# A change to a kernel

A Trainium2 kernel in raw Bass. Each change is traced through the code before it is run; then its result is given, and at the end why.

## The inputs

From the reference program:

~~~python
D_MODEL = 1024
BATCH = 1
SEQ = 256
DEPTH = 2
GRID_W = 64
CTX_LEN = 256
EPS = 1e-6
ROPE_THETA = 10000.0
F32 = jnp.float32
A_HEADS = 4
A_QK_DIM = 64
A_V_DIM = 2 * A_QK_DIM
A_WIDTH = A_HEADS * A_V_DIM
A_PROJ = 2 * (A_HEADS * 2 * A_QK_DIM) + A_WIDTH
Q_BLOCK = 128
B_HEADS = 8
B_HEAD = 64
B_WIDTH = B_HEADS * B_HEAD
B_DECAY_LORA = 64
B_AAA_LORA = 64
B_GATE_LORA = 128
B_GN_EPS = 64e-5
B_PROJ = 3 * B_WIDTH + B_DECAY_LORA + B_AAA_LORA + B_GATE_LORA
C_HEADS = 8
C_HEAD = 64
C_WIDTH = C_HEADS * C_HEAD
C_GROUPS = 2
C_REP = C_HEADS // C_GROUPS
C_STATE = 128
C_CONV = 5
C_CHUNK = 128
C_CONV_DIM = C_WIDTH + 2 * C_GROUPS * C_STATE
C_PROJ = C_WIDTH + C_CONV_DIM + 2 * C_HEADS
D_HEADS = 4
D_KEY = 64
D_VAL = 128
D_WIDTH = D_HEADS * D_VAL
D_GATE_LORA = 16
D_GATE_TAU = 16.0
D_CHUNK = 64
D_PROJ = 2 * D_HEADS * D_KEY + 2 * D_WIDTH + D_GATE_LORA
MLP_HIDDEN = 4 * D_MODEL
EVEN_IN = A_PROJ + B_PROJ
ODD_IN = C_PROJ + D_PROJ
MIX_WIDTH = A_WIDTH + B_WIDTH
def setup_inputs(seed=0):
    out = dict(first_inputs(seed))
    for name, value in second_inputs(seed + 1).items():
        if name != "x":
            out[name + "_2"] = value
    return out
def setup_inputs(seed=0):
    import zlib
    import numpy as np
    out = dict(_drawn_inputs(seed))
    spreads = {}
    factors = {'l0_norm1': 3.296,
     'l0_lam_q1': 4.634,
     'l0_lam_q2': 64.0,
     'l0_lam_k2': 4.171,
     'l0_subln': 10.654,
     'l0_w2_f': 8.0,
     'l0_w2_b': 8.0,
     'l0_a0': 8.0,
     'l0_k_k': 10.434,
     'l0_k_a': 3.922,
     'l0_lnx_w': 7.284,
     'l0_lnx_b': 43.844,
     'l1_conv_b': 6.772,
     'l1_d_skip': 200.0,
     'l1_ssm_norm': 28.752,
     'l1_gk_b_f': 8.0,
     'l1_gk_b_b': 8.0,
     'l1_gla_norm': 43.996,
     'sink_2': 8.0,
     'l0_norm2': 3.631,
     'l1_norm2': 5.185,
     'l1_dt_bias_f': 26.616,
     'l1_dt_bias_b': 29.624,
     'l1_a_log_b': 26.816,
     'l1_a_log_f': 8.0}
    for name, (base, spread) in spreads.items():
        noise = np.random.default_rng([zlib.crc32(name.encode()), seed]).standard_normal(out[name].shape)
        drawn = base * np.exp(spread * noise) if base else spread * noise
        out[name] = __import__('jax').numpy.asarray(drawn.astype(out[name].dtype))
    for name, factor in factors.items():
        out[name] = (out[name] * factor).astype(out[name].dtype)
    return out
~~~

## The kernel

This version passes the check below. Parts that the changes do not touch are left out, as marked.

~~~python
from contextlib import ExitStack
import numpy as np
import concourse.bass as bass
from concourse import mybir
F32 = mybir.dt.float32
F32R = mybir.dt.float32r
I32 = mybir.dt.int32
ALU = mybir.AluOpType
ACT = mybir.ActivationFunctionType
LOG_EXP = "natural_log_exp_and_others"
AX_X = mybir.AxisListType.X
P = 128
D = 1024
KT = D // P
LAT = 256
TOK = 512
CH = 128
NCH = TOK // CH
# ... lines 19 to 26 left out
C_IDENT, C_ONES, C_BLK, C_LE, C_GE = (P * n for n in range(5))
C_EPS = 5 * P
EPSILONS = (EPS, 1e-5, 64e-5)
C_FOLD = C_EPS + 4
MOD_BATCH = 10
C_OVER = C_FOLD + 2 * MOD_BATCH
# ... lines 33 to 48 left out
def first_constants():
    j, i = np.arange(P)[:, None], np.arange(P)[None, :]
    out = np.zeros((P, N_CONST), np.float32)
    out[:, C_IDENT:C_IDENT + P] = j == i
# ... lines 53 to 61 left out
    for lv in range(N_LEVELS + 1):
        b = 1 << lv
        low = (j // (2 * b) == i // (2 * b)) & ((j // b) % 2 == 1) & ((i // b) % 2 == 0)
        high = (j // (2 * b) == i // (2 * b)) & ((j // b) % 2 == 0) & ((i // b) % 2 == 1)
        for d, (of_inv, of_inv_t) in enumerate(((low, high), (high, low))):
# ... lines 67 to 69 left out
            else:
                for q in range(2):
                    at = C_FIRST + HALF * (2 * d + q)
                    mine, other = slice(HALF * q, HALF * q + HALF), slice(HALF * (1 - q), HALF * (1 - q) + HALF)
# ... lines 74 to 89 left out
    for r in range(P):
        if r % 32 < 2 * MOD_BATCH:
            out[r, C_FOLD + r % 32] = 1.0
# ... lines 93 to 137 left out
        self.net, self.nc, self.name, self.sems = net, net.nc, name, []
# ... lines 139 to 155 left out
        for first, last in zip(firsts, lasts):
# ... lines 157 to 159 left out
        self.net.cleared = self.sems
# ... lines 161 to 195 left out
def deep(w, parts):
    view = w.rearrange("(t k) (n m) -> n k t m", k=P, m=SW)
    depth = len(parts)
    ends = [0, *(int(n) for n in np.cumsum(parts))]
    across = SLOTS // depth
    return Weights(D // SW // across, 0,
                   lambda i, s: view[across * i + s // depth, :, ends[s % depth]:ends[s % depth + 1], :],
                   tuple(parts) * across, depth)
class Net:
    def __init__(self, nc, ctx, ins, out):
        self.nc, self.ins, self.out, self.cleared = nc, ins, out, []
        self.log_exp_loaded = False
        self.places, self.at = {}, -(-nc.sbuf_base // 32) * 32
        def sb(name, shape):
            self.places[name] = self.at
            tensor = nc.alloc_sbuf_tensor_at(name, shape, F32, offset=self.at)
            self.at += -(-4 * int(np.prod(shape[1:])) // 32) * 32
            return tensor
        self.XT = sb("XT", [P, KT, TOK])
        self.HT = sb("HT", [P, KT, TOK])
        self.PT = sb("PT", [P, 32, TOK])
        self.OT = sb("OT", [P, KT, TOK])
        self.RING = sb("RING", [P, SLOTS, KT * SW])
        self.CONST = sb("CONST", [P, N_CONST])
        self.PAR = sb("PAR", [P, 3 * P])
        self.MOD = sb("MOD", [P, 2 * 48, 2])
        self.AFF = sb("AFF", [P, 2 * 2, KT, 2])
        self.DER = sb("DER", [P, 40])
# ... lines 224 to 230 stand in the diff
        self.SINKROW = sb("SINKROW", [P, 16])
        self.LAMROW = sb("LAMROW", [P, 4, 64])
        self.LAM = sb("LAM", [P, 4])
        self.SC = sb("SC", [P, 9240])
        self.COND = sb("COND", [P, KT, 32 + 2 * (MOD_BATCH - 1)])
        self.HR, self.OR = (self.rounded(name, [P, KT, TOK]) for name in ("HT", "OT"))
# ... lines 237 to 240 left out
        self.ps = [ctx.enter_context(nc.psum_tensor(f"bank{b}", [P, 512], F32)) for b in range(8)]
        self.ring_loaded = [ctx.enter_context(nc.semaphore(f"ring{s}_loaded")) for s in range(SLOTS)]
        self.ring_base = [0] * SLOTS
        self.smalls_in = ctx.enter_context(nc.semaphore("smalls_in"))
    def rounded(self, name, shape):
        return self.nc.alloc_sbuf_tensor_at(name + "_rounded", shape, F32R, offset=self.places[name])
    def const(self, at, width=P):
        return self.CONST[:, at:at + width]
# ... lines 249 to 280 left out
class Operand:
    def __init__(self, high, low, whole=None):
        self.high, self.low, self.whole = high, low, whole
    def tiles(self):
        return self.whole.shape[1]
def three_passes(net, bank, s, m, kt, x, at, n, start, stop):
    high, low = net.high(s, m)[:, kt, :], net.low(s, kt, m)
    x_high, x_low = x.high[:, at, 0:n], x.low[:, at, 0:n]
    net.nc.tensor.matmul(bank[:, 0:n], high, x_high, start=start, stop=False)
    net.nc.tensor.matmul(bank[:, 0:n], high, x_low, start=False, stop=False)
    return net.nc.tensor.matmul(bank[:, 0:n], low, x_high, start=False, stop=stop)
def keep_busy(net, bank, count):
    for _ in range(count):
        net.nc.tensor.matmul(bank[:, 0:2 * P], net.const(C_ONES), net.const(C_IDENT, 2 * P), start=True, stop=True)
class Modulation:
    FIRST, HOSTED, ALL = 8, 16, 48
    def __init__(self, net, ctx):
        self.net, self.nc = net, net.nc
        self.summed, self.copied, self.folded = (ctx.enter_context(net.nc.semaphore(f"mod_{what}"))
                                                 for what in ("summed", "copied", "folded"))
        self.views = [net.ins[f"l{n}_mod_w"].rearrange("(t k) (n m) -> n k t m", k=P, m=SW) for n in range(2)]
# ... lines 302 to 329 left out
    def add(self, pe, n):
# ... lines 331 to 335 left out
        for i in range(2):
            for j in range(4):
                kt, group = 4 * i + j, slice(32 * j, 32 * j + 32)
# ... lines 339 to 347 left out
    def fold(self, pe, b):
        pe.wait_ge(self.copied, self.count(b))
        count = 2 * len(self.batches[b])
        for m in range(2):
            last = self.nc.tensor.matmul(self.batch_columns[:, b, m, 0:count], self.rows[:, P * m:P * m + P],
                                         self.net.const(C_FOLD, count), start=True, stop=True)
# ... lines 354 to 378 left out
        net, gain, at = self.net, COL[f"l{layer}_norm{half + 1}"], 48 * layer + 24 * half + 8
# ... lines 380 to 382 left out
class Part:
    def __init__(self, net, st, name, w, x, before=None, parted=False, banks=8):
        self.net, self.w, self.x, self.before, self.parted, self.banks = net, w, x, before, parted, banks
# ... lines 386 to 405 left out
        net, s, count = self.net, self.w.place(q), self.w.kts[q % SLOTS]
# ... lines 407 to 414 left out
    def low(self, dve, q, m):
        net, s, count = self.net, self.w.place(q), self.w.kts[q % SLOTS]
        whole, low = (net.ring_half(ring, s, m, count) for ring in (net.RING, net.RINGR))
        dve.wait_ge(self.high_ready, 2 * q + m + 1)
        net.nc.vector.tensor_tensor(low, whole, net.high4(s, m)[:, 0:count, :].bitcast(F32),
                                    ALU.subtract).then_inc(self.split_ready, 1)
# ... lines 421 to 428 left out
    def passes(self, q, m, kt, tokens, start=None, stop=None):
        net, s, depth, bank = self.net, self.w.place(q), self.w.depth, self.bank(q, m, tokens)
# ... lines 431 to 434 left out
        high, low = net.high4(s, m)[:, kt, :], net.low(s, kt, m)
        x_high, x_low = self.x.high[:, at, tokens], self.x.low[:, at, tokens]
        net.nc.tensor.matmul(bank[:, tokens], high, x_high, start=start, stop=False)
        net.nc.tensor.matmul(bank[:, tokens], high, x_low, start=False, stop=False)
        return net.nc.tensor.matmul(bank[:, tokens], low, x_high, start=False, stop=stop)
    def half(self, pe, q, m, tokens, wait=None):
        self.ready(pe, q, m)
        for kt in range(self.w.kts[q % SLOTS]):
# ... lines 443 to 446 left out
class Lead:
    TOKENS = (slice(0, LAT), slice(LAT, TOK))
    def __init__(self, net, st, layer, half):
        self.net, self.layer, self.half = net, layer, half
# ... lines 451 to 455 left out
        self.sums, self.square = net.LORA[:, 0, :], net.LORA[:, 1, :]
# ... lines 457 to 478 left out
        net, link = self.net, Chain(act, self.act_own)
# ... lines 480 to 492 left out
        net, tokens = self.net, self.TOKENS[j]
# ... lines 494 to 496 left out
    def low(self, dve, t, j):
        net, tokens = self.net, self.TOKENS[j]
        dve.wait_ge(self.high_ready, KT * j + t + 1)
        net.nc.vector.scalar_tensor_tensor(net.HR[:, t, tokens], net.HT[:, t, tokens], self.shift(t, j),
                                           net.OR[:, t, tokens].bitcast(F32), ALU.add,
                                           ALU.subtract).then_inc(self.split_ready, 1)
# ... lines 503 to 511 left out
def first_mlp_stage(net, w_out, w_ups, w_downs, w_in, in_order, in_widths):
# ... lines 513 to 517 left out
    everything = slice(0, TOK)
    lats, rest = Lead.TOKENS
    with Stage(net, "first_mlp") as st:
# ... lines 521 to 525 left out
        odd = Part(net, st, "in1", w_in, normed, down1, banks=4)
        run = [mixed, up0, down0, up1, down1, odd]
# ... lines 528 to 531 left out
        first_whole = min(q for q in range(odd.total) if in_widths(q // SLOTS, q % SLOTS) == TOK)
        own, inputs = st.sem("dve_own"), OddInputs(net, st, odd)
# ... lines 534 to 542 left out
        def _(pe):
# ... lines 544 to 603 left out
            first_two(odd, last_norm, False)
            for q in range(2, odd.total):
                for m in range(2):
                    odd.half(pe, q, m, slice(0, in_widths(q // SLOTS, q % SLOTS)),
# ... lines 608 to 612 left out
        def _(act):
# ... lines 614 to 624 left out
            for n, (part, q) in enumerate(slots):
                if part is not odd or q:
                    highs(n + 2)
                if part is odd:
                    inputs.on_act(act, q)
                if part in (up0, up1, odd):
                    for m in range(2):
                        act.wait_ge(part.used, 2 * q + m + 1)
                        if part is odd:
# ... lines 634 to 644 left out
        def _(dve):
# ... lines 646 to 656 left out
            def last_tiles(part, gate, lead):
# ... lines 658 to 666 left out
                else:
                    lead.apply(dve, 0, {2: lambda: rest_of(0), 4: lambda: rest_of(1)})
                    lows(len(slots) - odd.total + 2)
                lead.apply(dve, 1)
            mixed.low(dve, 0, 0)
            for t in range(KT):
                dve.wait_ge(operand_high, t + 1)
                nc.vector.tensor_tensor(mixed.x.low[:, t], mixed.x.whole[:, t], mixed.x.high[:, t].bitcast(F32),
                                        ALU.subtract).then_inc(operand_split, 1)
            mixed.low(dve, 0, 1)
            lows(1)
            for n, (part, q) in enumerate(slots):
                if part is not odd or q:
# ... lines 680 to 687 left out
                elif part in (up0, up1):
                    for m in range(2):
# ... lines 690 to 693 left out
                        nc.vector.tensor_tensor(low, whole, top.bitcast(F32),
                                                ALU.subtract).then_inc(hidden_split[part], 1)
# ... lines 696 to 709 left out
                elif part is odd:
                    inputs.on_dve(dve, link, q)
class OddInputs:
    def __init__(self, net, st, odd):
        self.net, self.odd, self.ssd, self.gla = net, odd, SsdMemory(net), GlaMemory(net)
        (self.w_high, self.w_split, self.down_raw, self.down_copied, self.dt_raw, self.abs_ready, self.e_ready,
         self.la_ready, self.cum_summed, self.cum_ready, self.gate_raw, self.gate_abs, self.gate_low,
         self.log_ready, self.convolved, self.gate_own) = (
            st.sem(f"odd_{what}") for what in (
# ... lines 719 to 728 stand in the diff
        self.bias = lambda d, t: net.par("l1_gk_b_f" if d == 0 else "l1_gk_b_b", t)
        whole = [net.PT[:, 30, :], net.PT[:, 31, :], net.SC[:, 8192:8704], net.SC[:, 8704:9216]]
        self.sums = ([v.rearrange("p (s m) -> p s m", m=LAT) for v in whole] +
                     [net.PT[:, t:t + n, LAT:TOK] for t, n in ((20, 2), (22, 2), (10, 1), (11, 1))])
        self.order = (6, 7, 0, 1, 2, 3, 4, 5)
        self.chain = Chain(net.nc.scalar, self.gate_own)
# ... lines 735 to 753 stand in the diff
            pe.wait_ge(self.la_ready, 1)
            cum = self.cum.rearrange("p (c n) -> p c n", n=16)
            for d, tri in enumerate((C_LE, C_GE)):
                nc.tensor.matmul(cum[:, :, 8 * d:8 * d + 8], net.const(tri), ssd.la[:, :, 8 * d:8 * d + 8], start=True,
                                 stop=True)
            nc.tensor.matmul(self.tot, net.const(C_ONES), ssd.la.rearrange("p c h -> p (c h)"), start=True,
                             stop=True).then_inc(self.cum_summed, 1)
            pe.wait_ge(self.gate_abs, 2)
            pe.wait_ge(self.gate_low, 2)
            self.gate(pe, 1, 0)
    def between(self, pe, q):
        if q == 6:
            self.gate(pe, 0, 1)
# ... lines 767 to 773 stand in the diff
        for t in range(2):
            act.wait_ge(self.gate_raw, 2 * d + t + 1)
            act.activation(gate[:, t, :], self.gate_bank(t), ACT.Abs, bias=self.bias(d, t)).then_inc(self.gate_abs, 1)
        act.wait_ge(self.gate_abs, 2 * d + 2)
        self.chain(act.activation(gate, gate, ACT.Exp, scale=-1.0))
        act.activation(gate, gate, ACT.Ln, bias=1.0).then_inc(self.log_ready, 1)
# ... lines 780 to 790 stand in the diff
            act.activation(ssd.e, ssd.e, ACT.Exp, scale=-1.0).then_inc(self.e_ready, 1)
            self.logs(act, 0)
        elif q == 8:
            self.logs(act, 1)
        elif q == 10:
            act.wait_ge(self.cum_ready, 1)
# ... lines 797 to 804 left out
    def convolve(self, dve, link, t):
        net, width = self.net, self.ssd.widths[t]
# ... lines 807 to 810 left out
        dve.wait_ge(self.odd.taken, 2 * slot + half + 1)
        link(dve.tensor_scalar(acc, x, tap(2), None, ALU.mult))
        for k in (0, 1, 3, 4):
            o = k - 2
            to, of = slice(max(0, -o), LAT - max(0, o)), slice(max(0, o), LAT - max(0, -o))
            step = dve.scalar_tensor_tensor(acc[:, :, to], x[:, :, of], tap(k), acc[:, :, to], ALU.mult, ALU.add)
            step.then_inc(self.convolved, 1) if k == 4 else link(step)
    def lows(self, dve, link, d):
        low = self.gla.low
        for t in range(2):
            dve.wait_ge(self.gate_raw, 2 * d + t + 1)
            dve.wait_ge(self.gate_abs, 2 * d + t + 1)
            dve.tensor_scalar(low[:, t, :], self.gate_bank(t), self.bias(d, t), 0.0, ALU.add,
                              ALU.min).then_inc(self.gate_low, 1)
        dve.wait_ge(self.gate_low, 2 * d + 2)
    def sum_logs(self, dve, link, d):
        low, cum = self.gla.low, self.gla.cum[:, d]
        dve.wait_ge(self.log_ready, d + 1)
        link(dve.tensor_tensor(low, low, cum.rearrange("p t c m -> p t (c m)"), ALU.subtract))
        for t in range(2):
            for c in range(NCH):
                into, of = cum[:, t, c, :], low[:, t, CH * c:CH * c + CH]
                if d:
                    into, of = into[:, ::-1], of[:, ::-1]
                last = dve.tensor_tensor_scan(into, self.net.const(C_ONES), of, 0.0, ALU.mult, ALU.add)
        link(last)
    def on_dve(self, dve, link, q):
        net, ssd = self.net, self.ssd
# ... lines 839 to 848 stand in the diff
            self.convolve(dve, link, 0)
            self.convolve(dve, link, 1)
        elif q == 6:
            dve.wait_ge(self.dt_raw, 1)
            raw = self.raw.rearrange("p (c h) -> p c h", h=16)
            link(dve.tensor_tensor(ssd.x, raw, per_head(net.HEADROW[:, 0:16]), ALU.add))
# ... lines 855 to 863 left out
            for odd in (13, 11, 9, 7, 5, 3):
                link(dve.scalar_tensor_tensor(ssd.poly, ssd.poly, 1.0 / odd, ssd.s2, ALU.add, ALU.mult))
# ... lines 866 to 874 left out
        elif q == 8:
# ... lines 876 to 878 left out
            dve.tensor_tensor(ssd.to_end, ssd.tot, ssd.cum, ALU.subtract).then_inc(self.cum_ready, 1)
# ... lines 880 to 884 left out
class Renewal:
    def __init__(self, net, st, name, y_gains, gains, y=None):
        self.net, self.y, self.y_gains, self.gains = net, y, y_gains, gains
# ... lines 888 to 892 left out
        self.sums, self.sums_2 = net.G2[:, 0:LAT], net.G2[:, LAT:2 * LAT]
        self.last_squares = [self.sums_2, net.WDG[:, :, :].rearrange("p t m -> p (t m)")]
        self.squares = [net.PT[:, 24 + t, 0:LAT] for t in range(KT)]
        self.scratch = net.LORA[:, 1, 0:LAT]
        self.r1, self.r2 = net.SC[:, 8192:8448], net.SC[:, 8448:8704]
    def add_first_squares(self, pool, link, part):
        of = self.y or self.x
# ... lines 900 to 928 left out
    def renew(self, dve, link, between={}):
# ... lines 930 to 935 left out
        def low(t):
            dve.wait_ge(self.high_ready, t + 1)
            vector.scalar_tensor_tensor(self.net.HR[:, t, 0:LAT], x[t], self.gains[t],
                                        self.net.OR[:, t, 0:LAT].bitcast(F32), ALU.mult,
                                        ALU.subtract).then_inc(self.split_ready, 1)
# ... lines 941 to 973 left out
class Recall:
    def __init__(self, net, st):
        self.net = net
# ... lines 977 to 980 left out
        self.raw, self.sums = net.HT[:, :, LAT:TOK], net.G2[:, LAT:2 * LAT]
    def load(self, sp):
        for a in range(2):
            sp.dma_start(self.rows[:, 4 * a:4 * a + 4, :],
                         self.net.ins["mem_2"][0, P * a:P * a + P, :].rearrange("p (t m) -> p t m", m=LAT)
                         ).then_inc(self.rows_in, 16)
    def turn(self, pe, f):
# ... lines 988 to 991 left out
        for a in range(2):
            last = self.net.nc.tensor.transpose(self.net.ps[6 + f % 2][:, P * a:P * a + P],
                                                self.rows[:, 4 * a + f // 2, P * (f % 2):P * (f % 2) + P],
                                                self.net.const(C_IDENT))
        last.then_inc(self.turned, 1)
    def copy(self, act, f):
        act.wait_ge(self.turned, f + 1)
        act.activation(self.raw[:, f, :], self.net.ps[6 + f % 2][:, 0:LAT], ACT.Copy).then_inc(self.copied, 1)
    def square(self, act, f):
# ... lines 1001 to 1003 left out
        act.activation(self.rows[:, f, :], self.raw[:, f, :], ACT.Square).then_inc(self.squared, 1)
# ... lines 1005 to 1018 left out
        into = SecondMemory(self.net).memory_root
        act.wait_ge(self.summed, 1)
        link(act.activation(into, self.net.ps[7][:, 0:LAT], ACT.Ln, scale=1.0 / D, bias=self.net.eps(EPS)))
        act.activation(into, into, ACT.Exp, scale=-0.5).then_inc(self.root_ready, 1)
class RecallSplit:
    def __init__(self, net, st, layer):
        self.net, self.mem = net, SecondMemory(net)
# ... lines 1026 to 1030 left out
    def low(self, dve, t):
        dve.wait_ge(self.high_ready, t + 1)
        self.net.nc.vector.scalar_tensor_tensor(self.net.OR[:, t, LAT:TOK], self.mem.memory[:, t, :], self.gains[t],
                                                self.net.XR[:, t, LAT:TOK].bitcast(F32), ALU.mult,
                                                ALU.subtract).then_inc(self.split_ready, 1)
class SecondInput(Part):
    def __init__(self, net, st, name, w, x, memory, before):
        super().__init__(net, st, name, w, x, before, banks=6)
# ... lines 1039 to 1041 left out
    def products(self, pe, renewal, recall_split):
        lats = slice(0, LAT)
# ... lines 1044 to 1064 left out
        net = self.net
# ... lines 1066 to 1071 left out
def rows_side_by_side(pe, part, q, split_ready, order=range(KT), slots=2):
    for n, kt in enumerate(order):
        pe.wait_ge(split_ready, n + 1)
        for s in range(slots):
            for m in range(2):
                if n == 0:
                    part.ready(pe, q + s, m)
                step = part.passes(q + s, m, kt, slice(0, LAT), n == 0, n == KT - 1)
# ... lines 1080 to 1083 left out
    into = net.XT[:, tile, 0:LAT]
# ... lines 1085 to 1099 left out
def second_mlp_stage(net, w_out, w_up, w_down, w_in, following):
# ... lines 1101 to 1103 left out
    lats, rest = slice(0, LAT), slice(LAT, TOK)
    gains = lambda name, layer: [net.par(name, KT * layer + t) for t in range(KT)]
    with Stage(net, "second_mlp") as st:
# ... lines 1107 to 1110 left out
        down = Part(net, st, "down1", w_down, hidden, up, banks=6)
        inward = SecondInput(net, st, "second_in0", w_in, normed, Operand(XR[:, :, rest], OR[:, :, rest]), down)
        run = [mixed, up, down, inward]
# ... lines 1114 to 1122 left out
        at_up, at_down, at_in = mixed.total, mixed.total + up.total, mixed.total + up.total + down.total
        @st.sync
        def _(sp):
            sp.dma_start(mem.turn.bitcast(I32), net.ins["positions_2"][0].partition_broadcast(P)).then_inc(where_in, 16)
            sp.dma_start(net.CONST[:, C_OVER:C_OVER + N_CONST2], net.ins["const_2"]).then_inc(const_in, 16)
# ... lines 1128 to 1131 left out
        def _(pool):
# ... lines 1133 to 1135 left out
            renewal.add_first_squares(pool, link, down)
            renewal.add_second_squares(pool, link)
        @st.tensor
        def _(pe):
# ... lines 1140 to 1152 left out
            for q in range(down.total):
                for m in range(2):
                    down.half(pe, q, m, lats, (hidden_split, KT * q + 1) if q < down.w.depth and m == 0 else None)
            inward.products(pe, renewal, recall_split)
        @st.scalar
        def _(act):
# ... lines 1159 to 1166 left out
            for n, (part, q) in enumerate(runner.slots):
# ... lines 1168 to 1177 left out
                if n == at_in - 1:
                    for k in range(2):
                        act.wait_ge(down.taken, down.tiles - 1 + k)
# ... lines 1181 to 1205 left out
                if part is down and q < 4:
# ... lines 1207 to 1211 left out
        def _(dve):
# ... lines 1213 to 1233 left out
            for t in range(KT):
                dve.wait_ge(operand_high, t + 1)
                nc.vector.tensor_tensor(mixed.x.low[:, t], mixed.x.whole[:, t], mixed.x.high[:, t].bitcast(F32),
                                        ALU.subtract).then_inc(operand_split, 1)
            mixed.low(dve, 0, 1)
            runner.lows(dve, 1)
            for n, (part, q) in enumerate(runner.slots):
# ... lines 1241 to 1244 left out
                for m in range(2):
# ... lines 1246 to 1248 left out
                    elif part is up:
# ... lines 1250 to 1253 left out
                        nc.vector.tensor_tensor(low, whole, top.bitcast(F32), ALU.subtract).then_inc(hidden_split, 1)
                    elif part is down and q % part.w.depth == part.w.depth - 1:
# ... lines 1256 to 1271 left out
                if part is down and q < 4:
# ... lines 1273 to 1276 left out
class LatentLead:
    def __init__(self, net, st, layer, half):
        self.net, self.layer, self.half = net, layer, half
# ... lines 1280 to 1283 left out
        self.sums = net.G2[:, 0:LAT]
        self.last_squares = [net.G2[:, LAT:2 * LAT], net.WDG[:, :, :].rearrange("p t m -> p (t m)")]
        self.scratch = net.LORA[:, 1, 0:LAT]
# ... lines 1287 to 1322 left out
    def apply(self, dve):
        net, vector = self.net, self.net.nc.vector
# ... lines 1325 to 1329 left out
        for t in range(KT):
# ... lines 1331 to 1333 left out
            vector.scalar_tensor_tensor(net.HR[:, t, 0:LAT], net.HT[:, t, 0:LAT], self.shift(t),
                                        net.OR[:, t, 0:LAT].bitcast(F32), ALU.add,
                                        ALU.subtract).then_inc(self.split_ready, 1)
class SecondMixers:
    def __init__(self, net, st, layer, squares):
        self.net, self.nc, self.mem, self.layer, self.squares = net, net.nc, SecondMemory(net), layer, squares
# ... lines 1340 to 1381 left out
        net, nc, mem = self.net, self.nc, self.mem
# ... lines 1383 to 1476 left out
        net, mem = self.net, self.mem
# ... lines 1478 to 1540 left out
    def on_dve(self, dve, link, weights):
        net, nc, mem = self.net, self.nc, self.mem
# ... lines 1543 to 1557 left out
        def maxima(u):
            sink, most = self.heads[u][3], mem.stat[:, u, 0:2]
            dve.wait_ge(self.scored, u // 2 + 1)
            if self.has_sink(u):
                if u >= 4:
                    dve.wait_ge(self.turned, u - 3)
                both = mem.prob[:, u % 4].rearrange("p q k -> p (q k)")
# ... lines 1565 to 1617 left out
class LastRows:
    def __init__(self, net, st, down, gains):
        self.net, self.down, self.gains = net, down, gains
# ... lines 1621 to 1626 left out
        self.sums = net.G2[:, 0:LAT]
        self.last_squares = [net.G2[:, LAT:2 * LAT], net.WDG[:, :, :].rearrange("p t m -> p (t m)")]
# ... lines 1629 to 1632 left out
        last = [(down.first_bank + t) % down.banks for t in (KT - 2, KT - 1)]
# ... lines 1634 to 1638 left out
    def turn_x(self, pe, n):
# ... lines 1640 to 1642 left out
        for t in range(4):
            step = self.net.nc.tensor.transpose(self.x_bank[:, P * t:P * t + P],
                                                self.net.XT[:, 4 * h + t, P * a:P * a + P], self.net.const(C_IDENT))
# ... lines 1646 to 1649 left out
    def take(self, act, t, bank):
        if t < KT - 2:
            act.activation(self.squares[t], bank, ACT.Square).then_inc(self.squared, 1)
            act.activation(self.y[t], bank, ACT.Copy, scale=self.gains[t]).then_inc(self.down.taken, 1)
# ... lines 1654 to 1672 left out
        of = self.last_squares[n - 1] if n else self.sums
# ... lines 1674 to 1679 left out
    def turn(self, pe, t):
        for a in range(2):
            step = self.net.nc.tensor.transpose(self.banks[t // 4][a][:, P * (t % 4):P * (t % 4) + P],
                                                self.y[t][:, P * a:P * a + P], self.net.const(C_IDENT))
        if t % 4 == 3:
            step.then_inc(self.turned, 1)
    def on_pe(self, pe):
        pe.wait_ge(self.down.taken, KT - 2)
# ... lines 1688 to 1707 left out
        into = self.piece(self.rows, 0, 1)
# ... lines 1709 to 1723 left out
def second_layer_stage(net, layer, w_out, w_ffn_in, w_ffn_out, w_in, following):
# ... lines 1725 to 1727 left out
    lats, rest = slice(0, LAT), slice(LAT, TOK)
    gains = lambda name, n: [net.par(name, KT * n + t) for t in range(KT)]
    last = layer == 1
# ... lines 1731 to 1733 left out
    group_roots = [net.SC[:, 8192:8448], net.SC[:, 8448:8704], net.WDG[:, :, :].rearrange("p t m -> p (t m)")]
    group_banks = [net.ps[0][:, lats], net.ps[1][:, lats], net.ps[6][:, lats]]
    with Stage(net, f"second_layer{layer}") as st:
# ... lines 1737 to 1740 left out
        down = Part(net, st, "ffn_out", w_ffn_out, hidden, gates, banks=6)
        run = [out, gates, down]
        if not last:
            inward = SecondInput(net, st, "second_in", w_in, normed, Operand(XR[:, :, rest], OR[:, :, rest]), down)
# ... lines 1745 to 1749 left out
        if last:
            ending = LastRows(net, st, down, gains("g_post_ffn_2", layer))
# ... lines 1752 to 1761 left out
        at_in = at_down + down.total
# ... lines 1763 to 1772 left out
        def _(pool):
# ... lines 1774 to 1785 left out
            else:
                fed.add_first_squares(pool, link, down)
                fed.add_second_squares(pool, link)
        @st.tensor
        def _(pe):
# ... lines 1791 to 1818 left out
            for q in range(down.total):
                for m in range(2):
                    down.half(pe, q, m, lats, (hidden_split, sum(down.w.kts[:q]) + 1) if q < down.w.depth and m == 0
# ... lines 1822 to 1829 left out
        def _(act):
# ... lines 1831 to 1850 left out
            for n, (part, q) in enumerate(runner.slots):
# ... lines 1852 to 1857 left out
                for m in range(2):
# ... lines 1859 to 1869 left out
                    elif part is down and q % part.w.depth == part.w.depth - 1:
                        act.wait_ge(down.used, 2 * q + m + 1)
                        tile, bank = down.tile(q, m), down.bank(q, m)[:, lats]
# ... lines 1873 to 1877 left out
                        act.activation(OT[:, tile, lats], bank, ACT.Copy).then_inc(down.taken, 1)
# ... lines 1879 to 1882 left out
                if part is down and q == 0:
                    load_log_exp(net, act)
                if part is down and not last and 2 <= q < 10:
                    recall_split.high(act, q - 2)
                if part is down and last and 4 <= q < 8:
# ... lines 1888 to 1898 left out
        def _(dve):
# ... lines 1900 to 1906 left out
            def low(n):
                t = order[n]
                dve.wait_ge(group_high, n + 1)
                nc.vector.tensor_tensor(out.x.low[:, t], out.x.whole[:, t], out.x.high[:, t].bitcast(F32),
                                        ALU.subtract).then_inc(group_split, 1)
# ... lines 1912 to 1924 left out
            for n, (part, q) in enumerate(runner.slots):
# ... lines 1926 to 1929 left out
                for m in range(2):
# ... lines 1931 to 1936 left out
                    elif part is gates:
# ... lines 1938 to 1944 left out
                        nc.vector.tensor_tensor(low, whole, top.bitcast(F32), ALU.subtract).then_inc(hidden_split, 1)
                    elif part not in (out, gates, down) and q:
# ... lines 1947 to 1950 left out
                if part is down and not last and 2 <= q < 10:
                    recall_split.low(dve, q - 2)
                if n == at_in - 1 and last:
                    for m in range(2):
                        ending.scale_last(dve, m, down.bank(q, m)[:, lats])
# ... lines 1956 to 1965 left out
    of, into = (v.rearrange("p (s m) -> p s m", m=LAT) for v in (net.PT[:, 12 + t, :], neighbour_sums(net, t)))
# ... lines 1967 to 1969 left out
def first_stage(net, mod, w_in):
    nc, ins, n_first = net.nc, net.ins, mod.FIRST
# ... lines 1972 to 1980 left out
    parts = ((0, 0), (1, LAT))
    everything = slice(0, TOK)
# ... lines 1983 to 1990 left out
    with Stage(net, "first") as st:
# ... lines 1992 to 1994 left out
        zeroed, c_turned, c_ready, turned = st.sem("zeroed"), st.sem("c_turned"), st.sem("c_ready"), st.sem("turned")
# ... lines 1996 to 2005 left out
        smalls_in = net.smalls_in
# ... lines 2007 to 2011 left out
        def fetch_rows(queue, some):
            for g, r, name, count in some:
                a = ins[name]
                if len(a.shape) == 2:
# ... lines 2016 to 2020 left out
        def _(sp):
            sp.dma_start(net.CONST[:, 0:C_OVER], ins["const_1"][:, 0:C_OVER]).then_inc(const_in, 16)
            for n, name in enumerate(("x", "ctx")):
                for t in range(2):
                    sp.dma_start(tokens[:, 2 * n + t, :], ins[name][0, P * t:P * t + P, :]).then_inc(x_in[2 * n + t], 16)
# ... lines 2026 to 2033 left out
            sp.dma_start(net.CONST[:, C_OVER:N_CONST], ins["const_1"][:, C_OVER:N_CONST]).then_inc(late_in, 16)
            w1 = ins["l1_w_in"]
            for at, col in ((0, 1536), (16, 3088)):
                sp.dma_start(net.WDG[:, :, at:at + 16],
                             w1[:, col:col + 16].rearrange("(t k) m -> k t m", k=P)).then_inc(late_in, 16)
            part.fetch_all(sp, None)
            for n, q in ((17, 9), (18, 10), (19, 11), (16, 12)):
                sp.wait_ge(part.used, 2 * q + 2)
                mod.fetch(sp, n)
            sp.wait_ge(late_in, 48)
        @st.gpsimd
# ... lines 2045 to 2060 stand in the diff
            for layer in range(2):
                for g in range(4):
                    o = 64 * (g % 2)
                    pool.dma_start(net.WF[o:o + 64, layer, g // 2, o:o + 64],
                                   ins["w_fourier_2"][layer, g]).then_inc(smalls_in, 16)
            pool.wait_ge(smalls_in, 16 * (len(small) + 8))
# ... lines 2067 to 2072 left out
        def _(pe):
            ident = net.const(C_IDENT)
            def add(k):
# ... lines 2076 to 2078 left out
                for i in range(2):
                    for j in range(4):
                        kt, group = 4 * i + j, slice(32 * j, 32 * j + 32)
# ... lines 2082 to 2084 left out
            def fold(k):
# ... lines 2086 to 2088 left out
                for m in range(2):
                    last = nc.tensor.matmul(sections[:, 2 * k + m, :], mod_rows[k % 2][:, P * m:P * m + P],
                                            net.const(C_FOLD, 2), start=True, stop=True)
# ... lines 2092 to 2184 left out
            def turn_values(t):
                pe.wait_ge(part.taken, 21 + t)
                for h in range(4):
                    last = nc.tensor.transpose(net.ps[2 + t][:, P * h:P * h + P], net.PT[:, 8 + h, CH * t:CH * t + CH], ident)
# ... lines 2189 to 2207 left out
        def _(act):
# ... lines 2209 to 2218 left out
            def operand(p):
# ... lines 2220 to 2222 left out
                for j, at in parts:
# ... lines 2224 to 2232 left out
            act.wait_ge(zeroed, 1)
# ... lines 2234 to 2288 left out
        def _(dve):
# ... lines 2290 to 2308 left out
            def shift(p):
                modulate(p)
                dve.wait_ge(normed, 2 * p + 1)
                for j, at in parts:
# ... lines 2313 to 2316 left out
            def split(p):
                for t in (2 * p, 2 * p + 1):
                    dve.wait_ge(high_ready, t + 1)
                    nc.vector.tensor_tensor(HR[:, t, :], HT[:, t, :], OR[:, t, :].bitcast(F32),
                                            ALU.subtract).then_inc(split_ready, 1)
# ... lines 2322 to 2371 left out
            split(0)
# ... lines 2373 to 2377 left out
            split(1)
            lows(2)
            shift(2)
            split(2)
            shift(3)
            split(3)
# ... lines 2384 to 2387 left out
            k_a = net.PAR[:, COL["l0_k_a"]:COL["l0_k_a"] + 4]
            nc.vector.tensor_scalar(net.DER[:, 28:32], k_a, -1.0, 1.0, ALU.mult, ALU.add)
            nc.vector.tensor_scalar(net.DER[:, 32:33], net.par("l0_subln"), 1.0 - LAM_INIT, None, ALU.mult)
            for q in range(part.total):
                if q >= 2:
                    lows(q + 2)
# ... lines 2394 to 2400 stand in the diff
                    lam = net.LAMROW[:, :, :].rearrange("p (a b) d -> p a b d", b=2)
                    link(nc.vector.tensor_tensor(lam[:, :, 0, :], lam[:, :, 0, :], lam[:, :, 1, :], ALU.mult))
                    nc.vector.tensor_reduce(net.LAM[:, 0:2], lam[:, :, 0, :], AX_X, ALU.add).then_inc(lam_sums, 1)
                elif q == 7:
                    dve.wait_ge(lam_exp, 1)
                    link(nc.vector.tensor_tensor(net.LAM[:, 0:1], net.LAM[:, 3:4], net.LAM[:, 2:3], ALU.subtract))
                    link(nc.vector.tensor_scalar(net.LAM[:, 0:1], net.LAM[:, 0:1], LAM_INIT, None, ALU.subtract))
# ... lines 2408 to 2412 left out
def diff_attention_stage(net, mod, first_slot, last_slot):
# ... lines 2414 to 2424 left out
    with Stage(net, "diff_attention") as st:
# ... lines 2426 to 2443 left out
        def _(pe):
            def score(u):
# ... lines 2446 to 2449 left out
                for m in range(2):
                    rows = slice(64 * m, 64 * m + 64)
# ... lines 2452 to 2468 left out
            for u, (h, q) in enumerate(units):
# ... lines 2470 to 2474 left out
                for t in range(first_key(q), NCH):
                    last = nc.tensor.transpose(net.ps[4 + u % 2][:, P * t:P * t + P],
                                               mixed[:, u % 2, P * t:P * t + P], net.const(C_IDENT))
# ... lines 2478 to 2558 left out
        net.log_exp_loaded = True
def inverse_roots(net, act, own, ready, steps):
    load_log_exp(net, act)
    for n, (sem, value, into, of, scale, eps) in enumerate(steps):
# ... lines 2563 to 2568 left out
    for _, _, into, _, _, _ in steps:
        act.activation(into, into, ACT.Exp, scale=-0.5).then_inc(ready, 1)
class RwkvMemory:
    def __init__(self, net):
# ... lines 2573 to 2591 left out
        small = net.SC[:, 7200:7360].rearrange("p (n t c) -> p n t c", n=5, t=4)
        self.mid, self.end, self.near, self.far = small[:, 0], small[:, 1], small[:, 2, :, 0:4], small[:, 3, :, 0:4]
# ... lines 2594 to 2603 left out
def half(n):
    return slice(HALF * n, HALF * n + HALF)
# ... lines 2606 to 2609 left out
        into, of = mem.cum_pairs[:, t, c, :], mem.sig_pairs[:, t, c, :]
        if d:
            into, of = into[:, ::-1], of[:, ::-1]
        last = nc.vector.tensor_tensor_scan(into, mem.ones, of, 0.0, ALU.mult, ALU.add)
    return last
def centre_decays(nc, dve, mem, d, link, cum_ready, carry_ready):
# ... lines 2616 to 2620 left out
    nc.vector.tensor_tensor(flat(mem.cum), flat(mem.cum),
                            mem.mid.rearrange("p t c -> p (t c)").unsqueeze(2).to_broadcast([P, 32, HALF]),
                            ALU.subtract).then_inc(cum_ready, 1)
    dve.wait_ge(cum_ready, 1)
    nc.vector.tensor_tensor(flat(mem.sig), flat(mem.cum), flat(mem.sig), ALU.subtract).then_inc(cum_ready, 1)
    mids, ends = (v.rearrange("p t (c q) -> p t c q", q=2) for v in (mem.mid, mem.end))
    nc.vector.tensor_tensor(mem.near, mids[:, :, :, second], mids[:, :, :, first], ALU.subtract)
    link(nc.vector.tensor_tensor(mem.far, ends[:, :, :, second], mids[:, :, :, second], ALU.subtract))
    for j in range(3):
        c, after = order[j], order[j + 1]
        step = nc.vector.tensor_tensor(mem.far[:, :, c], mem.far[:, :, c], mids[:, :, after, first], ALU.add)
    step.then_inc(carry_ready, 1)
def rwkv_prepare_stage(net, mod, first_slot, last_slot):
# ... lines 2634 to 2644 left out
    with Stage(net, "rwkv_prepare") as st:
# ... lines 2646 to 2660 left out
        def _(pe):
            def rates(t):
                if t == 3:
                    pe.wait_ge(a_ready, 1)
                nc.tensor.matmul(a_in[t], net.LORA[64:128, 0, P * t:P * t + P], net.PT[64:128, lora, :],
                                 start=True, stop=True).then_inc(a_summed, 1)
            def decays(t):
                nc.tensor.matmul(decay_in[t], net.LORA[0:64, 0, P * t:P * t + P], net.PT[0:64, lora, :],
# ... lines 2669 to 2688 left out
            for c in range(NCH):
# ... lines 2690 to 2697 left out
                for t in range(4):
                    last = nc.tensor.transpose(turned_in[c][:, P * t:P * t + P], mem.v_pairs[:, t, c, :],
                                               net.const(C_IDENT))
# ... lines 2701 to 2784 left out
def rwkv_back_decay_stage(net, mod, first_slot, last_slot):
    nc, mem = net.nc, RwkvMemory(net)
    mod.plan(first_slot, last_slot)
    with Stage(net, "rwkv_back_decay") as st:
# ... lines 2789 to 2798 left out
        def _(pe):
            for t in range(4):
                nc.tensor.matmul(net.ps[t][:, :], net.LORA[0:64, 1, P * t:P * t + P], net.PT[0:64, 24, :],
# ... lines 2802 to 2841 left out
def rwkv_chunks_stage(net, d):
# ... lines 2843 to 2848 left out
    ident = net.const(C_IDENT)
# ... lines 2850 to 2858 left out
    with Stage(net, f"rwkv_chunks{d}") as st:
# ... lines 2860 to 3034 left out
        def _(dve):
# ... lines 3036 to 3049 left out
            for lv in LV:
                for x, cp in enumerate(pairs):
                    dve.wait_ge(x_ready, level_done(lv, x))
                    for o in range(2):
# ... lines 3054 to 3056 left out
                        nc.vector.tensor_tensor(inv, inv, bank, ALU.subtract).then_inc(doubled, 1)
# ... lines 3058 to 3175 left out
class SsdMemory:
    def __init__(self, net):
        sc = net.SC
        small = net.LORA[:, :, :].rearrange("p a m -> p (a m)")
# ... lines 3180 to 3209 left out
        self.low = pt[:, 2048:3072].rearrange("p (t m) -> p t m", t=2)
# ... lines 3211 to 3536 left out
def gla_scan_stage(net, following):
# ... lines 3538 to 3546 left out
    with Stage(net, "gla_scan") as st:
# ... lines 3548 to 3562 left out
        def _(pe):
# ... lines 3564 to 3612 left out
            def results(pair):
                both = [(h, head(h)[1], net.ps[4 + h]) for h in (2 * pair, 2 * pair + 1)]
# ... lines 3615 to 3681 left out
        def _(dve):
            link = Chain(dve, own)
            def mask(n):
# ... lines 3685 to 3687 left out
                for odd in range(2):
                    raw = net.ps[unit_banks(n)[odd]][:, 0:256].rearrange("p (h m) -> p h m", m=P)
                    nc.vector.tensor_tensor(mem.att[d][:, c, odd::2, :], raw, tri, ALU.mult).then_inc(att_ready, 1)
# ... lines 3691 to 3740 left out
class SecondMemory:
    def __init__(self, net):
        small = net.PT[:, :, LAT:TOK]
# ... lines 3744 to 3760 left out
def program(nc, ins, out):
    with ExitStack() as ctx:
        net = Net(nc, ctx, ins, out)
        both, lat = (lambda i, s: TOK), (lambda i, s: LAT)
# ... lines 3765 to 3796 left out
def kernel(**inputs):
# ... lines 3798 to 3802 left out
    ins = {name: nc.dram_tensor(f"in_{name}", a.shape, mybir.dt.from_np(a.dtype), kind="ExternalInput").ap()
# ... lines 3804 to 3808 left out
~~~

## The check

Each version is built for the chip and then run in the instruction-level simulator with its race detector on. The run must end, and the outputs must be finite and agree with the reference within bounds. A version can fail by a data race, a semaphore race, a deadlock, NaN or inf, wrong values, a read of memory that it has not written, or a refusal by the build. The simulator fills memory that was never written with NaN and refuses most reads of bytes that still belong to an earlier tile.

## Change 1, to the kernel above

~~~diff
--- before.py
+++ after.py
@@ -224,7 +224,7 @@
         self.LORA = sb("LORA", [P, 2, 512])
         self.G2 = sb("G2", [P, 512])
         self.WDG = sb("WDG", [P, KT, 32])
-        self.GUP = sb("GUP", [16, 2, 256])
+        self.GUP = sb("GUP", [64, 2, 256])
         self.WF = sb("WF", [P, 2, 2, P])
         self.HEADROW = sb("HEADROW", [P, 40])
         self.DSKIP = sb("DSKIP", [P, 4])
@@ -719,10 +719,9 @@
                 "w_high", "w_split", "down_raw", "down_copied", "dt_raw", "abs_ready", "e_ready", "la_ready",
                 "cum_summed", "cum_ready", "gate_raw", "gate_abs", "gate_low", "log_ready", "convolved", "gate_own"))
         split = net.PR[:, 28:30, :].rearrange("p t m -> p (t m)")
-        self.high, self.low = (split[:, n:n + 384].rearrange("p (t m) -> p t m", m=48) for n in (0, 384))
-        self.parts = [(slice(0, 16), net.WDG[:, :, 16:32]), (slice(16, 32), net.WDG[:, :, 0:16]),
-                      (slice(32, 48), net.WDG[:, :, 0:16])]
-        self.down = net.G2[0:48, :]
+        self.both = split[:, 0:KT * 64].rearrange("p (t m) -> p t m", m=64)
+        self.high, self.low = self.both[:, :, 0:32], self.both[:, :, 32:64]
+        self.down = net.G2[0:64, :]
         small = net.ps[6][:, 0:192].rearrange("p (n m) -> p n m", m=64)
         self.raw, self.cum, self.tot = (small[:, n] for n in range(3))
         self.gate_bank = lambda t: net.ps[4 + t][:, :]
@@ -735,19 +734,17 @@
     def on_pe(self, pe, q):
         net, nc, ssd = self.net, self.net.nc, self.ssd
         if q == 4:
-            pe.wait_ge(self.w_split, 3)
+            pe.wait_ge(self.w_split, 1)
             for kt in range(KT):
-                x_high, x_low = self.odd.x.high[:, kt, :], self.odd.x.low[:, kt, :]
-                into = net.ps[7][0:48, :]
-                nc.tensor.matmul(into, self.high[:, kt, :], x_high, start=(kt == 0), stop=False)
-                nc.tensor.matmul(into, self.high[:, kt, :], x_low, start=False, stop=False)
-                last = nc.tensor.matmul(into, self.low[:, kt, :], x_high, start=False, stop=(kt == KT - 1))
+                for n, (w, of) in enumerate(((self.high, self.odd.x.low), (self.both, self.odd.x.high))[::1 if kt else -1]):
+                    last = nc.tensor.matmul(net.ps[7][0:w.shape[-1], :], w[:, kt, :], of[:, kt, :],
+                                            start=(kt == 0 and n == 0), stop=(kt == KT - 1 and n == 1))
             last.then_inc(self.down_raw, 1)
         elif q == 5:
             pe.wait_ge(self.down_copied, 1)
             for c in range(NCH):
-                last = nc.tensor.matmul(self.raw[:, 16 * c:16 * c + 16], self.down[32:48, CH * c:CH * c + CH],
-                                        net.const(C_IDENT)[32:48, 32:48], start=True, stop=True)
+                last = nc.tensor.matmul(self.raw[:, 16 * c:16 * c + 16], self.down[:, CH * c:CH * c + CH],
+                                        net.const(C_FOLD, 16)[0:64], start=True, stop=True)
             last.then_inc(self.dt_raw, 1)
             self.gate(pe, 0, 0)
         elif q == 7:
@@ -767,7 +764,7 @@
         elif q == 8:
             self.gate(pe, 1, 1)
     def gate(self, pe, d, t):
-        self.net.nc.tensor.matmul(self.gate_bank(t), self.net.GUP[:, d, P * t:P * t + P], self.down[0:16, :],
+        self.net.nc.tensor.matmul(self.gate_bank(t), self.net.GUP[:, d, P * t:P * t + P], self.down,
                                   start=True, stop=True).then_inc(self.gate_raw, 1)
     def logs(self, act, d):
         gate = self.gla.cum[:, d].rearrange("p t c m -> p t (c m)")
@@ -780,11 +777,10 @@
     def on_act(self, act, q):
         net, ssd = self.net, self.ssd
         if q == 3:
-            for into, w in self.parts:
-                act.activation(self.high[:, :, into], w, ACT.Copy).then_inc(self.w_high, 1)
+            act.activation(self.high, net.WDG[:, :, :], ACT.Copy).then_inc(self.w_high, 1)
         elif q == 5:
             act.wait_ge(self.down_raw, 1)
-            act.activation(self.down, net.ps[7][0:48, :], ACT.Copy).then_inc(self.down_copied, 1)
+            act.activation(self.down, net.ps[7][0:64, :], ACT.Copy).then_inc(self.down_copied, 1)
         elif q == 6:
             act.activation(ssd.e_a, net.HEADROW[:, 16:32], ACT.Exp)
             act.wait_ge(self.abs_ready, 1)
@@ -839,10 +835,8 @@
         per_head = lambda v: v.unsqueeze(1).to_broadcast([P, NCH, 16])
         all_of = lambda v: v.rearrange("p c h -> p (c h)")
         if q == 4:
-            for n, (into, w) in enumerate(self.parts):
-                dve.wait_ge(self.w_high, n + 1)
-                dve.tensor_tensor(self.low[:, :, into], w, self.high[:, :, into].bitcast(F32),
-                                  ALU.subtract).then_inc(self.w_split, 1)
+            dve.wait_ge(self.w_high, 1)
+            dve.tensor_tensor(self.low, net.WDG[:, :, :], self.high.bitcast(F32), ALU.subtract).then_inc(self.w_split, 1)
             self.convolve(dve, link, 6)
             self.convolve(dve, link, 7)
         elif q == 5:
@@ -2045,16 +2039,18 @@
         def _(pool):
             pool.memset(net.COND[:, :, :], 0.0).then_inc(zeroed, 1)
             pool.memset(net.WF[:, :, :, :], 0.0).then_inc(zeroed, 1)
+            pool.memset(net.GUP[:, :, :], 0.0).then_inc(zeroed, 1)
             small = [(net.LORA[0:64, 0, :], ins["l0_w2_f"]), (net.LORA[0:64, 1, :], ins["l0_w2_b"]),
-                     (net.LORA[64:128, 0, :], ins["l0_a2"]), (net.G2[:, :], ins["l0_g2"]),
-                     (net.GUP[:, 0, :], ins["l1_gk_up_f"]), (net.GUP[:, 1, :], ins["l1_gk_up_b"])]
+                     (net.LORA[64:128, 0, :], ins["l0_a2"]), (net.G2[:, :], ins["l0_g2"])]
+            for d, name in enumerate(("l1_gk_up_f", "l1_gk_up_b")):
+                small += [(net.GUP[32 * j + 16:32 * j + 32, d, :], ins[name]) for j in range(2)]
             for n, name in enumerate(("l1_dt_bias_f", "l1_dt_bias_b", "l1_a_log_f", "l1_a_log_b",
                                       "l1_d_skip")):
                 small.append((net.HEADROW[:, 8 * n:8 * n + 8], ins[name].partition_broadcast(P)))
             small.append((net.SINKROW[:, :], ins["sink_2"].rearrange("a b -> (a b)").partition_broadcast(P)))
             for n, name in enumerate(("l0_lam_q1", "l0_lam_k1", "l0_lam_q2", "l0_lam_k2")):
                 small.append((net.LAMROW[:, n, :], ins[name].partition_broadcast(P)))
-            pool.wait_ge(zeroed, 2)
+            pool.wait_ge(zeroed, 3)
             pool.wait_ge(mod.summed, n_first)
             for into, of in small:
                 pool.dma_start(into, of).then_inc(smalls_in, 16)
@@ -2394,7 +2390,7 @@
                 if q - weighed_at + n_first in late:
                     weigh(q - weighed_at + n_first)
                 if q == 5:
-                    dve.wait_ge(smalls_in, 16 * (6 + 5 + 1 + 4 + 8))
+                    dve.wait_ge(smalls_in, 16 * (8 + 5 + 1 + 4 + 8))
                     skip = net.HEADROW[:, 32:40].rearrange("p (t h) -> p t h", h=2)
                     for h in range(2):
                         nc.vector.tensor_copy(net.DSKIP[64 * h:64 * h + 64, :], skip[64 * h:64 * h + 64, :, h])
~~~

### Trace

1. Hunks in order.
 - `GUP` grows from 16 to 64 partitions, free shape `[2, 256]` unchanged.
 - `OddInputs` replaces `high`, `low` and `parts` by `both` (64 columns per kt in `PR` tile 28), with `high` as columns 0:32 and `low` as 32:64. `down` becomes `G2[0:64]`.
 - `on_pe` q 4: two matmuls per kt into `ps[7]`, wait on `w_split` now 1. q 5: `dt` matmul over 64 rows against `C_FOLD`.
 - `gate` contracts 64 rows of `GUP` and `down`.
 - `on_act`: one copy to `high`, one `w_high` increment; copy of `ps[7][0:64]`.
 - `on_dve`: one subtract, one wait, one `w_split` increment.
 - gpsimd: third memset and `zeroed` increment, four `GUP` DMAs in place of two, wait 3.
 - vector: `smalls_in` target 16 * (8 + 5 + 1 + 4 + 8).

2. `GUP` space. `sb` advances by `4 * np.prod(shape[1:])` = 4 * 512 = 2048 bytes either way. No later tensor moves, and partitions 16 to 63 of that range belonged to no other name from `sb`. This closes.

3. What do the new rows mean? `WDG[:, :, 0:16]` is loaded from column 1536 and `WDG[:, :, 16:32]` from column 3088. With `C_PROJ` = 512 + 1024 + 16 = 1552, column 1536 is the 16 dt columns; 1552 + 512 + 1024 = 3088 is the gate columns. So `both[:, kt, :]` holds dt high, gate high, dt low, gate low, 16 each. Old `down[32:48]` was dt and old `down[0:16]` the gate input; the new rows are 0:16 and 32:48 for dt, 16:32 and 48:64 for the gate.

4. Accumulation in `ps[7]`. At kt = 0 the step is -1, so the order is `(both, x.high)` with n = 0, start true, 64 rows, then `(high, x.low)`, start false, 32 rows. At kt = 3 the order is `(high, x.low)`, then `(both, x.high)`, neither flagged. At kt = 7 the last is `(both, x.high)` with n = 1 and stop true. Does a write without start reach a row that start did not clear? The Trainium skill's PSUM page says the first-matmul flag clears the bits over the bank and the quadrants written; 64 rows write quadrants 0 and 1, and the reversed order at kt = 0 puts that one first. Had the 32-row product come first, quadrant 1 would have been left with stale bits. Rows 0:32 collect high·x_high plus high·x_low over eight kt, rows 32:64 collect low·x_high. Their sum is the old three-product result.

5. Shapes. `w.shape[-1]` is 32 or 64, matching the output slice; the moving operand is `[128, 512]`, the output 512 fp32 = 2 KiB, one bank. Both operands remain the rounded type. `last` is the 64-row product, which carries `down_raw`. Legal.

6. The split's ordering. The scalar engine writes `high` from `WDG` and increments `w_high` once to 1. The vector engine waits for 1, subtracts, and increments `w_split` to 1. The tensor engine waits for 1, and through it for the scalar write. The old totals of 3 are gone on every printed side: three increments became one and each wait became 1.

7. The layout is interleaved now. Could the early scalar write hit bytes it previously left to the later vector write? Old `high` was columns 0:384 of the tile pair; new `high` is spread over 0:512, so columns 384:512 are partly written by the scalar engine at q 3. Those bytes are still `PT` tile 28, the same tile it wrote before. By `on_act(act, 3)` the scalar loop has passed `act.wait_ge(part.used, 2 * q + m + 1)` for odd q 2, so the tensor engine has finished q 2, and the `down1` products precede odd in `run`. The tensor engine completes matmuls in order, so hidden-tile reads are over. The vector-engine uses of that tile for `up1` feed those products. `both` ends at 512, inside the old 768. The vector write of `low` is disjoint from its read of `high`.

8. dt at q 5. `self.down[:, CH * c:CH * c + CH]` is `[64, 128]` and `net.const(C_FOLD, 16)[0:64]` is `[64, 16]`, both fp32, both from partition 0. `C_FOLD` has `out[r, C_FOLD + r % 32] = 1.0` for `r % 32 < 20`. Column h < 16 is therefore 1 at rows h and 32 + h only; rows 16 to 19 and 48 to 51 have their ones at columns 16 to 19, outside the slice. The result at c = 0 is columns 0:16 of `raw`, at c = 3 columns 48:64: dt high part plus dt low part. The constants sit below `C_OVER`, loaded by the first DMA of `const_1`, and the printed rewrite from `C_OVER` comes later.

9. Gate. `GUP[:, d, P * t:P * t + P]` is `[64, 128]` and `down` is `[64, 512]`. Rows 32j + 16 to 32j + 31 hold the up weights for j = 0, 1: rows 16:32 and 48:64, exactly the gate rows. The rows 0:16 and 32:48 are zero by memset and multiply finite dt values. Without the memset those rows would be NaN in the simulator; it covers `GUP[:, :, :]` in full.

10. Memset against DMA. `zeroed` gets 1 from `COND`, 2 from `WF`, 3 from `GUP`, and `pool.wait_ge(zeroed, 3)` precedes every DMA in `small`. `act.wait_ge(zeroed, 1)` still names the `COND` memset, which stays first. The Pool skill page warns that consecutive Pool instructions are no barrier between cores; here the three write distinct tensors and the DMAs wait on completion counts.

11. `smalls_in`. `small` has 4 + 4 + 5 + 1 + 4 = 18 entries, plus 8 `WF` DMAs = 26, so 416. Vector waits 16 * 26 = 416; Pool waits `16 * (len(small) + 8)` = 416. Both are the full total, so no partial count can stand for another. Other waiters, if any, are in lines left out.

12. `G2[0:64]`. Rows 48:64 were loaded with `l0_g2` for the first layer; old `down` already overwrote rows 0:48 over all 512 columns at this point, so full-height users are already ordered. The scalar engine writes all 64 rows from `ps[7][0:64]` after `down_raw`, and both readers follow `down_copied`. Bank 7 already spanned quadrants 0 and 1 with 48 rows.

13. Weighing. No fault follows from the printed lines. The riskiest new access is the 64-row contraction in `gate`, which reads `GUP` rows no weight DMA fills; `pool.memset(net.GUP[:, :, :], 0.0)` with `pool.wait_ge(zeroed, 3)` closes it. The next is the start flag in step 4, closed by the reversed order at kt = 0. The forecast is that the version passes, with the residual risk in omitted waits on `smalls_in`.

Verdict before the run: it passes the check (chance of passing: 90 in 100).

### Result

The version passed the check. It also gave the right result on a Trainium2 chip.

## Why change 1 passed

A near version failed with a semaphore race:

~~~text
SemaphoreRace: DVE (I-1620) waits for semaphore $104 smalls_in >= 384, which can be met by Pool (I-151) (incremented it to 16), Pool (I-152) (incremented it to 32), Pool (I-153) (incremented it to 48), Pool (I-154) (incremented it to 64), Pool (I-155) (incremented it to 80), Pool (I-156) (incremented it to 96), Pool (I-157) (incremented it to 112), Pool (I-158) (incremented it to 128), Pool (I-159) (incremented it to 144), Pool (I-160) (incremented it to 160), Pool (I-161) (incremented it to 176), Pool (I-162) (incremented it to 192), Pool (I-163) (incremented it to 208), Pool (I-164) (incremented it to 224), Pool (I-165) (incremented it to 240), Pool (I-166) (incremented it to 256), Pool (I [cut]
~~~

From that version to this one:

~~~diff
--- before.py
+++ after.py
@@ -2391,5 +2391,5 @@
                     weigh(q - weighed_at + n_first)
                 if q == 5:
-                    dve.wait_ge(smalls_in, 16 * (6 + 5 + 1 + 4 + 8))
+                    dve.wait_ge(smalls_in, 16 * (8 + 5 + 1 + 4 + 8))
                     skip = net.HEADROW[:, 32:40].rearrange("p (t h) -> p t h", h=2)
                     for h in range(2):
~~~

The place most easily broken is the count on `smalls_in`. The change turns two `GUP` loads into four, so `small` has 4 + 4 + 5 + 1 + 4 = 18 entries; with the 8 `WF` loads that is 26 DMAs and a full count of 416. The line that keeps it right is `dve.wait_ge(smalls_in, 16 * (8 + 5 + 1 + 4 + 8))` = 416.

The near version differs only there: it kept `6 + 5 + 1 + 4 + 8` = 24, so 384. Its message names "DVE (I-1620) waits for semaphore $104 smalls_in >= 384" and lists Pool increments from I-151 on, cut after the sixteenth. With 26 DMAs raising one semaphore, 384 is a partial count that does not say which loads have landed. The Trainium skill's DMA page supports this: nothing orders DMAs across the 16 DMA engines, and an intermediate value does not tell which bytes have landed. Before the change 24 DMAs made 384 the full total, which protected the same line.

The new zero rows of `GUP` come from the memset, and its weight rows are kept from that memset by `pool.wait_ge(zeroed, 3)`: three memsets give exactly 3 before any DMA in `small`. The first product at kt = 0 has 64 rows with `start`, so both quadrants' bits are cleared.

The trace in hindsight. Step 11 decided it: 18 + 8 = 26, 416 on both printed waits, and the near run shows the contrary case at 384, a partial count that can be met before every load has landed. Steps 4 and 10 close the accumulation order and the memset order soundly. Step 7 rests partly on left-out lines (the stage's product order and the other uses of `PT` tile 28), as does step 12 with "already ordered" for users of `G2`; the pass under the race detector settles those orderings for the simulator, and the chip run gave the right result. Step 11's doubt about other waiters on `smalls_in` is settled by the pass as well.

To carry over. When a change adds or splits DMAs that increment a shared semaphore, recount the total and check every wait written as a literal sum, since a partial count across several DMAs that nothing orders does not identify which of them have landed.
